# A change to a kernel

A Trainium2 kernel in raw Bass. Each change is traced through the code before it is run; then its result is given, and at the end why.

## The inputs

From the reference program:

~~~python
D_MODEL = 2048
BATCH = 1
SEQ = 256
DEPTH = 1
DEC_BATCH = 8
DEC_SEQ = 4
PAST_LEN = 256
PAGE_SIZE = 128
D_MIX = D_MODEL
CONV_CH = D_MIX // 2
CONV_W = 31
N_HEADS = 8
HEAD_DIM = (D_MIX - CONV_CH) // N_HEADS
ATT_W = N_HEADS * HEAD_DIM
ROT_DIM = HEAD_DIM // 4
ROPE_THETA = 500000.0
WINDOWS = (128, 512, 2048)
DILATIONS = (1, 4, 16)
Q_BLOCK = 128
WIN_MAX = max(WINDOWS)
ATT_SCALE = HEAD_DIM ** -0.5
IN_COLS = 2 * CONV_CH + 3 * ATT_W
N_ADA = 6
PEER_HEADS = 8
PEER_NKEYS = 128
PEER_DK = 128
PEER_TOPK = 16
N_EXPERTS = PEER_NKEYS * PEER_NKEYS
TOK_BLOCK = 128
EPS = 1e-6
kernel_name = 'hymba_conformer_dilated_peer_decode_step'
_drawn_inputs = setup_inputs
def setup_inputs(seed: int = 0) -> dict:
    key = jax.random.key(seed)
    ks = jax.random.split(key, 24)
    def nrm(k, shape, scale):
        return jax.random.normal(k, shape, jnp.float32) * scale
    lw = min(WIN_MAX, PAST_LEN)
    return {
        'x_prompt': nrm(ks[0], (BATCH, SEQ, D_MODEL), 1.0),
        'x_sample': nrm(ks[1], (DEC_BATCH, DEC_SEQ, D_MODEL), 1.0),
        'cache_k': nrm(ks[2], (DEPTH, DEC_BATCH, lw, N_HEADS, HEAD_DIM), 1.0),
        'cache_v': nrm(ks[3], (DEPTH, DEC_BATCH, lw, N_HEADS, HEAD_DIM), 1.0),
        'state_conv': nrm(ks[4], (DEPTH, DEC_BATCH, CONV_W - 1, CONV_CH), 0.5),
        'c_prompt': nrm(ks[5], (BATCH, D_MODEL), 1.0),
        'c_sample': nrm(ks[6], (DEC_BATCH, D_MODEL), 1.0),
        'w_ada': nrm(ks[7], (DEPTH, D_MODEL, N_ADA * D_MODEL), 0.1 * D_MODEL ** -0.5),
        'b_ada': nrm(ks[8], (DEPTH, N_ADA * D_MODEL), 0.01),
        'norm1_g': 1.0 + nrm(ks[9], (DEPTH, D_MODEL), 0.02),
        'w_in': nrm(ks[10], (DEPTH, D_MODEL, IN_COLS), D_MODEL ** -0.5),
        'conv_w': nrm(ks[11], (DEPTH, CONV_W, CONV_CH), CONV_W ** -0.5),
        'conv_b': nrm(ks[12], (DEPTH, CONV_CH), 0.01),
        'conv_ln_g': 1.0 + nrm(ks[13], (DEPTH, CONV_CH), 0.02),
        'conv_ln_b': nrm(ks[14], (DEPTH, CONV_CH), 0.01),
        'attn_out_g': 1.0 + nrm(ks[15], (DEPTH, N_HEADS, HEAD_DIM), 0.02),
        'w_out': nrm(ks[16], (DEPTH, D_MIX, D_MODEL), D_MIX ** -0.5),
        'norm2_g': 1.0 + nrm(ks[17], (DEPTH, D_MODEL), 0.02),
        'peer_wq': nrm(ks[18], (DEPTH, D_MODEL, PEER_HEADS * 2 * PEER_DK), D_MODEL ** -0.5),
        'peer_keys': nrm(ks[19], (DEPTH, PEER_HEADS, 2, PEER_NKEYS, PEER_DK), PEER_DK ** -0.5),
        'peer_u': nrm(ks[20], (DEPTH, N_EXPERTS, D_MODEL), D_MODEL ** -0.5),
        'peer_v': nrm(ks[21], (DEPTH, N_EXPERTS, D_MODEL), PEER_HEADS ** -0.5),
        'final_g': 1.0 + nrm(ks[22], (D_MODEL,), 0.02),
    }
def setup_inputs(seed=0):
    import zlib
    import numpy as np
    out = dict(_drawn_inputs(seed))
    spreads = {}
    factors = {'conv_b': 3.907,
     'conv_ln_g': 25.892,
     'conv_ln_b': 52.957,
     'final_g': 22.194,
     'attn_out_g': 18.397,
     'norm2_g': 14.639}
    for name, (base, spread) in spreads.items():
        noise = np.random.default_rng([zlib.crc32(name.encode()), seed]).standard_normal(out[name].shape)
        drawn = base * np.exp(spread * noise) if base else spread * noise
        out[name] = jnp.asarray(drawn.astype(out[name].dtype))
    for name, factor in factors.items():
        out[name] = (out[name] * factor).astype(out[name].dtype)
    return out
~~~

## The kernel

This version passes the check below. Parts that the changes do not touch are left out, as marked.

~~~python
from contextlib import ExitStack
import concourse.bass as bass
from concourse import mybir
F32 = mybir.dt.float32
F32R = mybir.dt.float32r
BF16 = mybir.dt.bfloat16
U32 = mybir.dt.uint32
ALU = mybir.AluOpType
ACT = mybir.ActivationFunctionType
AX_X = mybir.AxisListType.X
P = 128
D = 2048
KC = D // P
SEQ = 256
DB, DS = 8, 4
TS = DB * DS
T = SEQ + TS
NC = 1 + DB
# ... lines 19 to 21 left out
CT = 8
# ... lines 23 to 27 left out
H = 8
# ... lines 29 to 47 left out
UNIT = 1024
# ... lines 49 to 51 left out
ADA_FIRST = 8
ADA_MID = 8
ADA_MIXER = 4
ADA_BEFORE = ADA_FIRST + ADA_MID
ADA_LAST = ADA_TILES - ADA_BEFORE - ADA_MIXER
MID_QUAD = 2
Q_GLU = 0
Q_QKV = Q_GLU + CT
Q_OUT = Q_QKV + 12
Q_WQ = Q_OUT + KC // 2
Q_PEER = Q_WQ + KC // 2
CW = 32
# ... lines 64 to 80 left out
JOBS = [(0, 0), (0, 1), (1, 0), (2, 0), (3, 0), (1, 1), (4, 0), (5, 0), (6, 0), (7, 0)]
# ... lines 82 to 87 left out
V_LNG, V_LNB, V_CB, V_AG = 48, 56, 64, 72
V_CW = 80
V_ADA = V_CW + CT * CONV_W
V_N = V_ADA + N_ADA * KC
# ... lines 92 to 97 left out
def layer_kernel(nc, xT_d, cT_d, glu0_d, w_ada_d, w_in_d, w_out_d, w_q_d, keys_d, u_d, v_d, u_rows, v_rows, ck_d, cv_d,
# ... lines 99 to 112 left out
    hi = [sb(f"hi{s}", [P, UNIT], F32R) for s in range(4)]
    lo = [sb(f"lo{s}", [P, UNIT], F32R) for s in range(4)]
# ... lines 115 to 117 left out
    act_hi, act_lo = act_hl[:, :, 0, :], act_hl[:, :, 1, :]
    x_at = base[0]
    xT = sb("xT", [P, KC, T])
    mods_at = base[0]
    mods = sb("mods", [P, N_ADA * KC, NC])
    vecs = sb("vecs", [P, V_N])
# ... lines 124 to 128 left out
    m_g2 = sb("m_g2", [P, KC, NC])
    m_g5 = sb("m_g5", [P, KC, NC])
    tmp_s = sb("tmp_s", [P, 2, TS])
# ... lines 132 to 141 left out
    conv_y = at("conv_y", [P, CT, T], F32, zone + 17920)
# ... lines 143 to 155 left out
    head_inv = at("head_inv", [H, T], F32, zone + 27136)
    head_rows = at("head_rows", [H, H, P], F32, zone + 67072)
# ... lines 158 to 162 left out
    oT = qkvT[:, 2 * H:3 * H, :]
# ... lines 164 to 223 left out
    with ExitStack() as ctx:
        def sem(name):
            return ctx.enter_context(nc.semaphore(name))
        zb = ctx.enter_context(nc.psum_tensor("zb", [P, 4, 512], F32))
        vb = ctx.enter_context(nc.psum_tensor("vb", [P, 4, 512], F32))
# ... lines 229 to 233 left out
        lo_ready = sem("lo_ready")
        unit_used = sem("unit_used")
        z_free = sem("z_free")
# ... lines 237 to 249 left out
        row_turned = sem("row_turned")
        mods_ready = sem("mods_ready")
# ... lines 252 to 256 left out
        h_hi = sem("h_hi")
        h_half = sem("h_half")
        h_split = sem("h_split")
# ... lines 260 to 298 left out
        inv_spread = sem("inv_spread")
        o_normed = sem("o_normed")
        x1_step = sem("x1_step")
        x1_tile = sem("x1_tile")
# ... lines 303 to 354 left out
        def load(sp, q, s, dst_src):
            sp.wait_ge(lo_ready, 4 * q + s + 1)
            if isinstance(q, int) and q in tiles_before:
                sp.wait_ge(ada_used, 8 * tiles_before[q] - 8 + s + 1)
            if isinstance(q, int) and q == Q_PEER:
                sp.wait_ge(ahead_used, s + 1)
            sp.dma_start(raw[s][:, :] if dst_src[0] is None else dst_src[0], dst_src[1]).then_inc(raw_in[s], 16)
        def split_hi(act, q, s):
            act.wait_ge(raw_in[s], 16 * q + 16)
            act.wait_ge(unit_used, 4 * q + s + 1)
            if isinstance(q, int) and q in tiles_before:
                act.wait_ge(ada_used, 8 * tiles_before[q] - 4 + s + 1)
            if isinstance(q, int) and q == Q_PEER:
                act.wait_ge(ahead_used, 2 * AHEAD - 8 + s + 1)
            act.activation(hi[s][:, :], raw[s][:, :], ACT.Copy).then_inc(hi_ready, 1)
        def split_lo(dve, q, s):
            dve.wait_ge(hi_ready, 4 * q + s + 1)
            if isinstance(q, int) and q == Q_PEER:
                dve.wait_ge(ahead_used, 2 * AHEAD - 4 + s + 1)
            if isinstance(q, int) and q == Q_OUT:
# ... lines 375 to 387 stand in the diff
                    w_h, w_l = hi[s][:, j * P:(j + 1) * P], lo[s][:, j * P:(j + 1) * P]
                    pe.matmul(zb[:, bank, 0:T], w_h, act_hi[:, k, :], start=(k == 0), stop=False)
                    pe.matmul(zb[:, bank, 0:T], w_h, act_lo[:, k, :], start=False, stop=False)
                    last = pe.matmul(zb[:, bank, 0:T], w_l, act_hi[:, k, :], start=False, stop=(k == KC - 1))
                last.then_inc(unit_used, 1)
        @block.sync
        def _(sp):
            def load_ada(slots, n, waits):
                for k in range(8):
                    if waits:
                        sp.wait_ge(ada_used, 8 * n - 8 + k + 1)
                    sp.dma_start(slots[k][:, :], w_ada_d[n, k]).then_inc(tile_here[k], 16)
            def load_ada_beside(n0, count, q):
                for k in range(8):
                    if k < 4:
                        sp.wait_ge(lo_ready, 4 * q + k + 1)
                    else:
                        sp.wait_ge(unit_used, 4 * q + k - 3)
# ... lines 406 to 418 stand in the diff
            with sp.Fori(1, ADA_FIRST - 1) as n:
                load_ada(ada_first, n, True)
            load_in(0)
            load_ada(ada_first, ADA_FIRST - 1, True)
            for j in range(CT + 12):
# ... lines 424 to 426 left out
                if 0 <= h < 2 * ADA_MID:
                    for k in range(4):
                        sp.wait_ge(ada_used, 8 * ADA_FIRST + (4 * h - 3 + k if h else 0))
                        u = 4 * (h % 2) + k
# ... lines 431 to 440 stand in the diff
                        sp.wait_ge(ada_used, 8 * n - 8 + k + 1)
                    sp.dma_start(ada_last[k][:, :], w_ada_d[n, k]).then_inc(tile_here[k], 16)
            load_proj(Q_WQ, KC // 2, w_q_d)
            for u in range(2 * AHEAD):
                k = ahead_slot(u)
                if u < 4:
                    sp.wait_ge(lo_ready, 4 * Q_PEER + u + 1)
                elif u < 12:
                    sp.wait_ge(unit_used, 4 * Q_PEER + u % 4 + 1)
                else:
                    sp.wait_ge(ahead_used, u - 7)
                sp.dma_start(ahead_in[k][:, :], u_d[u // 2][:, UNIT * (u % 2):UNIT * (u % 2 + 1)]) \
                    .then_inc(first_in[u] if u < 4 else tile_here[u % 8], 16)
            def load_u(q, i2):
                for s in range(4):
                    load(sp, q, s, (None, u_d[i2 + s // 2][:, UNIT * (s % 2):UNIT * (s % 2 + 1)]))
# ... lines 457 to 473 left out
        def _(pool):
            pool.memset(c_wide[:, :, :], 0.0).then_inc(zero_ready, 1)
            pool.wait_ge(x_in, 16)
            pool.tensor_tensor(sq[:, :, :], xT[:, :, :], xT[:, :, :], ALU.mult).then_inc(sq_ready, 1)
            pool.wait_ge(vecs_in, 16)
            pool.wait_ge(mods_ready, ADA_FIRST + 2)
            with pool.Fori(0, CT) as ct:
# ... lines 481 to 486 left out
                pool.tensor_tensor(out, window, taps, ALU.mult).then_inc(prod_step, 1)
# ... lines 488 to 493 left out
                pool.tensor_tensor(conv_y[:, bass.ds(ct, 1), SEQ:T].rearrange("p c t -> p t c"), prod[:, :, 0:1],
                                   prod[:, :, 1:2], ALU.add).then_inc(conv_s_done, 1)
                pool.wait_ge(conv_s_done, ct + 1)
            pool.wait_ge(z_half, CT)
            pool.dma_start(conv_out, glu[:, :, SEQ:GW]).then_inc(hist_out, 16)
# ... lines 499 to 506 left out
            pool.wait_ge(unit_used, 4 * Q_OUT + 4)
# ... lines 508 to 516 left out
            for n in range(4, 32):
                if n in (8, 16):
                    g = n // 16
                    if g:
                        pool.wait_ge(score_ready, JOBS.index((0, 1)) + 1)
# ... lines 522 to 525 left out
            pool.wait_ge(prob_ready, len(JOBS))
            pool.dma_start(keysT[:, :, :], keys_d).then_inc(keys_in, 16)
            pool.wait_ge(h_split, 3)
            pool.dma_start(spill_d, xT[:, :, :].rearrange("p k t -> p (k t)")).then_inc(spilled, 16)
# ... lines 530 to 585 left out
            pool.wait_ge(y_out, 16 * 4)
        @block.scalar
        def _(act):
# ... lines 589 to 594 stand in the diff
                act.activation(rs[:, :], total, ACT.Sqrt, bias=eps, scale=1.0 / n).then_inc(root_ready, 1)
            for dst, src, arrived in ((cT[:, :, :], cT_d, c_in), (xT[:, :, :], xT_d, x_in),
                                      (consts[:, :], consts_d, consts_in), (vecs[:, :], vecs_d, vecs_in)):
                act.dma_start(dst, src).then_inc(arrived, 16)
            act.sem_inc(z_free, 4)
            act.sem_inc(row_copied, 2)
            act.sem_inc(g_copied, 2)
            act.wait_ge(c_in, 16)
            act.wait_ge(zero_ready, 1)
            act.activation(c_wide[:, :, 0:NC], cT[:, :, :], ACT.Silu).then_inc(silu_done, 1)
            def ada_out(n, b):
                act.wait_ge(row_turned, n + 1)
                act.wait_ge(ada_used, 8 * n + 8)
                rows = zb[:, b, :] if small_bank(n) is zb else vb[:, 1 + b, :]
                act.activation(ada_row[b][:, :], rows, ACT.Copy).then_inc(row_copied, 1)
            def first_tile(n, b):
                ada_out(n, b)
            def normed_hi(c, done, scale, shift):
# ... lines 613 to 618 left out
                act.activation(act_hi[:, 4 * c:4 * c + 4, :], hF[:, 4 * c:4 * c + 4, :], ACT.Copy).then_inc(h_hi, 1)
# ... lines 620 to 633 left out
            quad_hi(Q_GLU)
            first_tile(ADA_FIRST - 1, 1)
# ... lines 636 to 638 left out
            act.wait_ge(mods_ready, ADA_FIRST + 2)
            def mid_row(j):
                h = j - MID_QUAD
                if 0 <= h < 2 * ADA_MID and h % 2:
# ... lines 643 to 649 stand in the diff
            for j in range(12):
                if j < 11:
                    quad_hi(Q_QKV + 1 + j)
                else:
                    act.wait_ge(unit_used, 4 * Q_OUT + 4)
                pair = zb[:, 2 * (j % 2):2 * (j % 2) + 2, 0:T]
                act.activation(qkvT[:, 2 * j:2 * j + 2, :], pair, ACT.Copy).then_inc(qkv_evac, 1)
                mid_row(CT + j)
            for g in range(6):
                n = TOK_TILES[g // 2][1]
                act.wait_ge(v_turned, g + 1)
                act.activation(v_tok[0:n, g // 2, 512 * (g % 2):512 * (g % 2) + 512], vb[0:n, g % 4, :], ACT.Copy) \
                    .then_inc(v_copied, 1)
            act.wait_ge(ln_centred, 1)
            act.activation(sq_ln[:, :, :], conv_y[:, :, :], ACT.Square).then_inc(ln_sq, 1)
# ... lines 665 to 674 left out
            def probs_out(n):
# ... lines 676 to 679 left out
                if sample:
# ... lines 681 to 683 left out
                    act.activation(pT[0:TS, 256:384], vb[0:TS, 2, 256:384], ACT.Copy).then_inc(pT_ready, 1)
                else:
                    act.activation(pT[:, :], vb[:, 2, 0:384], ACT.Copy).then_inc(pT_ready, 1)
            def attention_out(n):
                g, sample = JOBS[n]
                if sample:
                    act.wait_ge(o_rows, g + 1)
                    act.activation(o_row[:, :], vb[:, 3, 256:384], ACT.Copy).then_inc(o_rows_copied, 1)
                act.wait_ge(o_ready, n + 1)
                if sample:
                    act.activation(oT[:, 4 * g:4 * g + 4, SEQ:T],
                                   vb[:, 3, 256:384].rearrange("p (h t) -> p h t", h=4), ACT.Copy) \
                        .then_inc(o_copied, 1)
                else:
                    act.activation(oT[:, g, 0:SEQ], vb[:, 3, 0:256], ACT.Copy).then_inc(o_copied, 1)
            def ada_step(k):
                if k % 2:
                    ada_out(ADA_BEFORE + k // 2, k // 2 % 2)
            exps(0)
            root(zb[:, 1, 0:T], CT * P, ln_sqsum, 1)
            for n in range(len(JOBS)):
# ... lines 705 to 708 left out
                for k in ada[1:2]:
                    ada_step(k)
                if n + 1 < len(JOBS):
# ... lines 712 to 717 stand in the diff
                        last = act.activation(conv_y[:, ct, :], conv_y[:, ct, :], ACT.Silu,
                                              bias=vecs[:, V_LNB + ct:V_LNB + ct + 1],
                                              scale=vecs[:, V_LNG + ct:V_LNG + ct + 1])
                    last.then_inc(ln_out, 1)
                if n == SILU_JOBS + 1:
                    act.wait_ge(ln_out, SILU_JOBS)
                    act.activation(act_hi[:, 0:CT, :], conv_y[:, :, :], ACT.Copy).then_inc(h_hi, 1)
# ... lines 725 to 740 stand in the diff
                n, b = ADA_BEFORE + ADA_MIXER + k, k % 2
                act.wait_ge(row_turned, n + 3)
                for c in range(4):
                    last = act.activation(m_g5[:, 4 * k + c, :], vb[:, 3, 64 * b + NC * c:64 * b + NC * c + NC],
                                          ACT.Identity, bias=vecs[:, V_ADA + 4 * n + c:V_ADA + 4 * n + c + 1])
                last.then_inc(mods_ready, 1)
            for j in range(KC // 2):
                if j > 1 and j % 2:
                    last_mods(j // 2 - 1)
                if j < KC // 2 - 1:
                    split_hi(act, Q_OUT + 2 + j, 0)
                act.wait_ge(x1_tile, j + 2)
                act.activation(hF[:, 2 * j:2 * j + 2, :], xT[:, 2 * j:2 * j + 2, :], ACT.Square).then_inc(sq_ready, 1)
                if j < KC // 2 - 1:
                    for s in range(1, 4):
                        split_hi(act, Q_OUT + 2 + j, s)
# ... lines 757 to 762 left out
            act.wait_ge(h_split, 3)
            def score_copy(j):
# ... lines 765 to 767 left out
                act.activation(s_q[j % 2][:, :, :], vb[:, j % 2, :].rearrange("p (k d) -> p k d", k=4), ACT.Copy) \
                    .then_inc(s_copied, 1)
            for j in range(KC // 2):
                b = j % 2
                if j == 2:
                    act.wait_ge(spilled, 16)
                    act.wait_ge(hs_turned, 1)
                    for b2 in range(2):
                        act.activation(h_rows[b2][:, :, :], vb[:, 2 * b2:2 * b2 + 2, :], ACT.Copy).then_inc(hs_copied, 1)
                    for r in (0, NGT):
# ... lines 778 to 784 stand in the diff
                    last_mods(ADA_LAST - 1)
                act.activation(qpT[:, 2 * j:2 * j + 2, :], zb[:, 2 * b:2 * b + 2, 0:T], ACT.Copy).then_inc(qp_copied, 1)
                if j >= 2:
# ... lines 788 to 791 left out
            act.activation(s_s[:, :, :], vb[:, 3, :].rearrange("p (k d) -> p k d", k=4), ACT.Copy).then_inc(s_copied, 1)
# ... lines 793 to 796 left out
            def picks_out(tt):
                t0, n = TOK_TILES[tt]
                act.wait_ge(picks_turned, tt + 1)
                for c, dst in enumerate((i1T, i2T, gT)):
                    act.activation(dst[:, t0:t0 + n], zb[:, 2, c * P:c * P + n], ACT.Copy) \
                        .then_inc(picks_copied, 1)
            def ahead_out(i):
                act.wait_ge(ahead_used, 2 * i + 2)
                act.activation(gl_ahead[:, i, :], zb[:, i % 2, 0:ND], ACT.Gelu).then_inc(ahead_gelu, 1)
# ... lines 806 to 819 left out
            def gate_block(blk, b, first):
# ... lines 821 to 823 left out
                for k in range(4):
# ... lines 825 to 828 left out
                    act.activation(out, rows, ACT.Copy).then_inc(g_copied, 1)
# ... lines 830 to 839 left out
            def round_w(e, pp, par):
                out = w_first[par] if pp == 0 else w_rest[pp - 1]
                act.wait_ge(w_mid, e + 1)
                act.activation(out[:, :, 0, :], w_f[:, :, :], ACT.Copy).then_inc(w_hi_done, 1)
            def weigh_hi(g, pp, par):
# ... lines 845 to 848 left out
                act.activation(out[:, :, 0, :], w_f[:, :, :], ACT.Copy).then_inc(w_hi_done, 1)
            def keep_sums():
                act.activation(ys[:, :], vb[:, 2, :], ACT.Copy).then_inc(ys_copied, 1)
            def beside(n):
# ... lines 853 to 858 left out
                if n == token_unit(TS - 1) + 5:
                    act.wait_ge(ys_turned, 1)
                    act.activation(y_kept[:, :, :].rearrange("p k t -> p (k t)"), vb[:, 2, :], ACT.Copy).then_inc(ys_kept, 1)
# ... lines 862 to 908 left out
        def _(pe):
            pe.sem_inc(unit_used, 4)
            pe.sem_inc(row_turned, 2)
            pe.sem_inc(g_ready, 2)
# ... lines 913 to 933 left out
            def turn_row(n, b):
                pe.wait_ge(row_copied, n + 3)
                pe.wait_ge(mods_ready, n + 2)
                bank = small_bank(n)
                for c in range(4):
                    at_c = 64 * b + NC * c
                    last = pe.matmul(bank[:, 3, at_c:at_c + NC], ada_row[b][:, c * P:(c + 1) * P], sel,
# ... lines 941 to 948 left out
            pe.wait_ge(sq_ready, 1)
            channel_sum(vb[:, 2, 0:T], sq, KC, stat_ready)
            for n in range(1, ADA_FIRST):
# ... lines 952 to 962 stand in the diff
                if 2 <= h <= 2 * ADA_MID and h % 2 == 0:
                    turn_row(ADA_FIRST + h // 2 - 1, (h // 2 - 1) % 2)
            pe.wait_ge(masks_in, 16)
            pe.wait_ge(qkv_evac, KV_PAIRS)
            pe.wait_ge(mods_ready, ADA_BEFORE + 2)
# ... lines 968 to 975 left out
            for i in range(4):
                if i == 1:
                    pe.wait_ge(v_copied, 6)
                elif i >= 2:
# ... lines 980 to 1065 left out
            channel_sum(zb[:, 1, 0:T], sq_ln, CT, ln_sqsum)
            pe.wait_ge(root_ready, 2)
            for n in range(len(JOBS)):
                ada, more = ada_steps(n), n + 1 < len(JOBS)
# ... lines 1070 to 1078 left out
                mix_values(n, 0)
                for k in ada[2:3]:
                    ada_step(k)
                mix_values(n, 1)
# ... lines 1083 to 1100 stand in the diff
                pe.wait_ge(sq_ready, j + 2)
                for k in range(2):
                    done = pe.matmul(vb[:, 0, 0:T], ones, hF[:, bass.ds(2 * j + k, 1), :], start=(first and k == 0),
                                     stop=(last and k == 1))
# ... lines 1105 to 1120 stand in the diff
                    pe.wait_ge(s_copied, j - 1)
                for hp in range(2 * j, 2 * j + 2):
                    for tt in range(2):
                        at_hp = NK * (2 * tt + hp % 2)
                        pe.matmul(vb[:, j % 2, at_hp:at_hp + NK], qpT[:, hp, P * tt:P * tt + P], keysT[:, hp, :],
                                  start=True, stop=True)
# ... lines 1127 to 1135 stand in the diff
                for r in (0, NGT):
                    last = pe.matmul(vb[r:r + NGT, k // 4, P * (k % 4):P * (k % 4) + P], hF[:, k, ND:T], ident,
                                     start=True, stop=True)
            last.then_inc(hs_turned, 1)
            pe.wait_ge(keys_in, 16)
            q_pair(2)
# ... lines 1142 to 1144 left out
            for j in range(3, KC // 2):
                q_pair(j)
# ... lines 1147 to 1192 left out
            def u_quad(q, p, pp, n=None):
                for s in range(4):
# ... lines 1195 to 1197 left out
                    pe.wait_ge(lo_ready, 4 * q + s + 5)
                    for j in range(8):
                        k = 8 * (s % 2) + j
                        w_h, w_l = hi[s][:, j * P:(j + 1) * P], lo[s][:, j * P:(j + 1) * P]
# ... lines 1202 to 1206 left out
                    last.then_inc(unit_used, 1)
                    if n is not None:
                        beside(n + s)
            def v_unit(q, g, c, par):
                s, bank = c % 4, c % 2
                pe.wait_ge(vb_free, KC * g + c + 1)
                pe.wait_ge(lo_ready, 4 * q + s + 5)
# ... lines 1214 to 1221 left out
                last.then_inc(unit_used, 1)
# ... lines 1223 to 1280 left out
            for k in range(KC):
                if k % 4 == 0:
                    pe.wait_ge(sq_ready, KC // 2 + 2 + k // 4)
                last = pe.matmul(zb[:, 0, 0:T], ones, sq[:, k, :], start=(k == 0), stop=(k == KC - 1))
            last.then_inc(stat_ready, 1)
        @block.vector
        def _(dve):
# ... lines 1288 to 1290 left out
                return ins.then_inc(dve_step, 1)
            def settle():
                dve.wait_ge(dve_step, steps[0])
# ... lines 1294 to 1299 stand in the diff
                settle()
            def batches(ap):
                return ap[:, :, SEQ:T].rearrange("p k (b s) -> p k b s", b=DB)
            def normed_samples(c, scale, shift):
                h = batches(hF[:, 4 * c:4 * c + 4, :])
                mark(dve.tensor_tensor(h, h, scale[:, 4 * c:4 * c + 4, 1:NC].unsqueeze(3).to_broadcast([P, 4, DB, DS]),
                                       ALU.mult))
                settle()
                dve.tensor_tensor(h, h, shift[:, :, 1:NC].unsqueeze(3).to_broadcast([P, 4, DB, DS]), ALU.add) \
                    .then_inc(h_ready, 1)
            def normed_lo(c, done, hi_done):
                dve.wait_ge(h_ready, done + c + 1)
                dve.wait_ge(h_hi, hi_done + c + 1)
                last = part_lo(4 * c, 4 * c + 4, hF[:, 4 * c:4 * c + 4, :])
                if c % 2:
                    last.then_inc((h_half, h_split)[c // 2], 1)
            def part_lo(k0, k1, src):
                return dve.tensor_tensor(act_lo[:, k0:k1, :], src, act_hi[:, k0:k1, :].bitcast(F32), ALU.subtract)
            dve.sem_inc(lo_ready, 4)
            dve.sem_inc(mods_ready, 2)
            dve.sem_inc(glu_ready, 1)
            dve.sem_inc(rope_done, 1)
            dve.sem_inc(vb_free, 2)
            dve.sem_inc(z_sum, 2)
            dve.sem_inc(x1_tile, 1)
            dve.wait_ge(vecs_in, 16)
            def take_mods(n, b):
                dve.wait_ge(row_turned, n + 3)
                dve.tensor_tensor(mods[:, bass.ds(4 * n, 4), :],
                                  small_bank(n)[:, 3, 64 * b:64 * b + 4 * NC].rearrange("p (c r) -> p c r", c=4),
                                  vecs[:, bass.ds(V_ADA + 4 * n, 4)].unsqueeze(2).to_broadcast([P, 4, NC]),
                                  ALU.add).then_inc(mods_ready, 1)
# ... lines 1332 to 1334 left out
            def first_norm(c):
                ks = slice(4 * c, 4 * c + 4)
                dve.wait_ge(mods_ready, 2 * c + 4)
# ... lines 1338 to 1370 left out
            def mid_mods(j):
                h = j - MID_QUAD - 1
                if 2 <= h <= 2 * ADA_MID and h % 2 == 0:
                    take_mods(ADA_FIRST + h // 2 - 1, (h // 2 - 1) % 2)
            dve.wait_ge(glu0_in, 16)
            taps = [(ct, w, len(turn)) for turn in CONV_TURNS for w in range(CONV_W) for ct in turn]
            def convolve(n0, n1):
                for n in range(n0, n1):
                    ct, w, turn = taps[n]
                    out = conv_y[:, ct, 0:SEQ]
                    window = glu[:, ct, w:w + SEQ]
                    tap = vecs[:, V_CW + CONV_W * ct + w:V_CW + CONV_W * ct + w + 1]
                    if w == 0:
                        dve.tensor_scalar(out, window, tap, vecs[:, V_CB + ct:V_CB + ct + 1], ALU.mult, ALU.add) \
                            .then_inc(conv_step, 1)
                    else:
                        dve.wait_ge(conv_step, n - turn + 1)
                        dve.scalar_tensor_tensor(out, window, tap, out, ALU.mult, ALU.add).then_inc(conv_step, 1)
# ... lines 1389 to 1395 stand in the diff
                                  sig[:, 0:SEQ].unsqueeze(1), ALU.mult).then_inc(z_half, 1)
                new = row[:, :, GW_P:GW].rearrange("p c (b w) -> p (c b) w", b=DB)[:, :, HIST:GW_S]
                dve.tensor_tensor(new, zb[:, 2 * b, SEQ:T].rearrange("p (b s) -> p b s", b=DB),
                                  sig[:, SEQ:T].rearrange("p (b s) -> p b s", b=DB), ALU.mult) \
                    .then_inc(glu_ready, 1)
                dve.wait_ge(glu_ready, j + 2)
                dve.sem_inc(z_free, 2)
# ... lines 1403 to 1405 left out
            first = CONV_IN_GLU * (CT - 3)
            for j in range(12):
                mid_mods(CT + j)
                if j < 11:
                    quad_lo(Q_QKV + 1 + j)
                dve.wait_ge(qkv_evac, j + 1)
                dve.sem_inc(z_free, 2)
                convolve(first + (len(taps) - first) * j // 12, first + (len(taps) - first) * (j + 1) // 12)
            dve.wait_ge(conv_s_done, CT)
# ... lines 1415 to 1420 left out
            for i in range(4):
# ... lines 1422 to 1424 left out
                dve.tensor_tensor(r_t[:, :, :], (zb, vb)[i % 2][0:ROT, :, 0:T], sin, ALU.mult).then_inc(rope_step, 1)
                dve.tensor_tensor(rows, rows, cos, ALU.mult).then_inc(rope_step, 1)
                dve.wait_ge(rope_step, 2 * i + 2)
                dve.tensor_tensor(rows, rows, r_t[:, :, :], ALU.add).then_inc(rope_done, 1)
# ... lines 1429 to 1433 left out
            def front(n):
# ... lines 1435 to 1439 left out
                dve.scalar_tensor_tensor(sc[n % 2][:, 0:width], vb[:, n % 2, 0:width], SCALE,
                                         masks[:, neg:neg + width], ALU.mult, ALU.add).then_inc(masked, 1)
# ... lines 1442 to 1446 left out
            def back(n):
# ... lines 1448 to 1450 left out
                for c0, c1, c in JOB_COLS[sample]:
                    col = small[:, 6 * n + c + 2:6 * n + c + 3]
                    mark(dve.tensor_tensor_reduce(ex[n % 2][:, c0:c1], ex[n % 2][:, c0:c1],
                                                  masks[:, cnt + c0:cnt + c1], 1.0, 0.0, ALU.mult, ALU.add, col))
# ... lines 1455 to 1458 left out
                for c0, c1, c in JOB_COLS[sample]:
                    last = dve.tensor_scalar(ex[n % 2][:, c0:c1], ex[n % 2][:, c0:c1],
                                             small[:, 6 * n + c + 4:6 * n + c + 5], None, ALU.mult)
# ... lines 1462 to 1464 left out
            dve.tensor_tensor(conv_y[:, :, :], conv_y[:, :, :], over(rs[:, :], CT), ALU.mult).then_inc(ln_z, 1)
            def ada_step(k):
                if k and k % 2 == 0:
                    take_mods(ADA_BEFORE + k // 2 - 1, (k // 2 - 1) % 2)
            for n in range(len(JOBS)):
                ada = ada_steps(n)
# ... lines 1471 to 1476 stand in the diff
                    front(n + 1)
                for k in ada[2:4]:
# ... lines 1479 to 1520 stand in the diff
                ks = slice(4 * c, 4 * c + 4)
                mark(dve.tensor_tensor(hF[:, ks, :], xT[:, ks, :], over(rs[:, :], 4), ALU.mult))
# ... lines 1523 to 1530 stand in the diff
                settle()
                for r, row in rows:
                    dve.max_index(si_u[:, row, 0:8], sv[:, row, 0:8], src[:, r, :])
# ... lines 1534 to 1545 left out
            for j in range(KC // 2):
# ... lines 1547 to 1550 left out
                if j == 2:
                    for b2 in range(2):
                        dve.wait_ge(hs_copied, b2 + 1)
                        rest = h_rows[b2][NGT:ROWS, :, :]
# ... lines 1555 to 1561 stand in the diff
                best_keys(j)
            dve.wait_ge(s_copied, KC // 2 + 1)
            best_rows([(r, 32 + r) for r in range(4)], s_s, KC // 2)
            mark(dve.tensor_copy(io16[:, :], consts[:, K_IO16:K_IO16 + TOPK]))
            for tt, hn in enumerate(TOPK_HEADS):
# ... lines 1567 to 1569 left out
                mark(dve.tensor_tensor(cand[:, 0:hn, 0:16], first[:, :, 0:1].to_broadcast([P, hn, TOPK]), second, ALU.add))
                mark(dve.tensor_tensor(cand[:, 0:hn, 16:72].rearrange("n h (a b) -> n h a b", a=7),
                                       first[:, :, 1:8].unsqueeze(3).to_broadcast([P, hn, 7, 8]),
                                       second[:, :, 0:8].unsqueeze(2).to_broadcast([P, hn, 7, 8]), ALU.add))
                mark(dve.tensor_tensor(cand[:, 0:hn, 72:80], first[:, :, 8:16], second[:, :, 0:1].to_broadcast([P, hn, 8]),
                                       ALU.add))
# ... lines 1576 to 1630 left out
            dve.wait_ge(mods_ready, ADA_TILES + 2)
# ... lines 1632 to 1646 left out
            def add_halves(q, p, pp):
                b = pp % 2
                dve.wait_ge(unit_used, 4 * q + 8)
                halves = zb[:, 2 * b:2 * b + 2, 0:2 * ND].rearrange("p e (h t) -> p e t h", h=2)
                dve.tensor_reduce(zs[b][:, :, :], halves, AX_X, ALU.add).then_inc(z_sum, 1)
            def weigh(e, pp, par, gates_wait):
# ... lines 1653 to 1660 left out
                if pp == 0 and gates_wait is None:
# ... lines 1662 to 1665 left out
                dve.tensor_tensor(w_f[:, :, :].rearrange("p e (b t) -> p e b t", t=TB),
                                  values.rearrange("p e (b t) -> p e b t", t=TB), gates, ALU.mult).then_inc(w_mid, 1)
# ... lines 1668 to 1681 left out
            def column(t):
# ... lines 1683 to 1685 left out
                dve.tensor_scalar(w_col[t % 2][:, :], iota[:, 0:TS], consts[:, K_IOTA + t % TS:K_IOTA + t % TS + 1],
                                  w_s[:, t:t + 1], ALU.is_equal, ALU.mult).then_inc(w_col_ready, 1)
            def beside(n):
# ... lines 1689 to 1695 left out
                for i in batches_at(n, 6):
                    dve.wait_ge(hid_gelu, i + 1)
                    dve.tensor_tensor(w_s[:, 8 * i:8 * i + 8], hid_s[:, 8 * i:8 * i + 8],
                                      gT[:, ND + 8 * i:ND + 8 * i + 8], ALU.mult).then_inc(w_s_ready, 1)
# ... lines 1700 to 1718 left out
            def add_sums(q, g, c):
                dve.wait_ge(unit_used, 4 * q + c % 4 + 5)
                dve.tensor_tensor(acc[:, c, :, :], acc[:, c, :, :],
                                  vb[:, c % 2, 0:2 * ND].rearrange("p (h t) -> p h t", h=2), ALU.add).then_inc(vb_free, 1)
# ... lines 1723 to 1776 left out
            for c in range(KC):
# ... lines 1778 to 1780 left out
                dve.wait_ge(unit_used, 4 * q + c % 4 + 5)
# ... lines 1782 to 1788 left out
                if c % 4 == 3:
                    dve.wait_ge(vb_free, KC * (NG - 1) + c + 3)
                    dve.sem_inc(x2_ready, 1)
# ... lines 1792 to 1798 left out
def kernel(**a):
# ... lines 1800 to 1820 left out
    vecs = np.zeros((P, V_N), np.float32)
# ... lines 1822 to 1830 left out
    consts[:, K_SEL:K_SEL + NC] = np.tile(np.eye(CW, NC), (P // CW, 1))
# ... lines 1832 to 1877 left out
~~~

## The check

Each version is built for the chip and then run in the instruction-level simulator with its race detector on. The run must end, and the outputs must be finite and agree with the reference within bounds. A version can fail by a data race, a semaphore race, a deadlock, NaN or inf, wrong values, a read of memory that it has not written, or a refusal by the build. The simulator fills memory that was never written with NaN and refuses most reads of bytes that still belong to an earlier tile.

## Change 1, to the kernel above

~~~diff
--- before.py
+++ after.py
@@ -375,13 +375,25 @@
                 dve.wait_ge(cache_used, 25 + s)
             dve.tensor_tensor(lo[s][:, :], raw[s][:, :], hi[s][:, :].bitcast(F32), ALU.subtract) \
                 .then_inc(lo_ready, 1)
-        def project(pe, q, parity, tile=None, both_halves=None):
+        def open_unit(pe, q0, half, s, tile):
+            if half == 0:
+                pe.wait_ge(z_free, tile + s + 1)
+            pe.wait_ge(lo_ready, 4 * (q0 + half) + s + 5)
+            for j in range(8):
+                k = 8 * half + j
+                w_h, w_l = hi[s][:, j * P:(j + 1) * P], lo[s][:, j * P:(j + 1) * P]
+                pe.matmul(zb[:, s, 0:T], w_h, act_hi[:, k, :], start=(k == 0), stop=False)
+                pe.matmul(zb[:, s, 0:T], w_h, act_lo[:, k, :], start=False, stop=False)
+                last = pe.matmul(zb[:, s, 0:T], w_l, act_hi[:, k, :], start=False, stop=(k == KC - 1))
+            last.then_inc(unit_used, 1)
+        def open_quad(pe, q0, half, tile):
+            for s in range(4):
+                open_unit(pe, q0, half, s, tile)
+        def project(pe, q, parity, tile):
             for s in range(4):
                 bank = 2 * parity + s // 2
-                if s % 2 == 0 and tile is not None:
+                if s % 2 == 0:
                     pe.wait_ge(z_free, tile + s // 2 + 1)
-                if s % 2 and both_halves is not None:
-                    pe.wait_ge(h_split, both_halves)
                 pe.wait_ge(lo_ready, 4 * q + s + 5)
                 for j in range(8):
                     k = 8 * (s % 2) + j
@@ -406,13 +418,19 @@
                     sp.dma_start(ada_in[k][:, :], w_ada_d[n0, k]).then_inc(tile_here[k], 16)
                 with sp.Fori(1, count) as n:
                     load_ada(ada_in, n + n0, True)
+            def load_opening(q0, half, w_d):
+                for s in range(4):
+                    load(sp, q0 + half, s, (None, w_d[s][:, UNIT * half:UNIT * (half + 1)]))
             def load_proj(q0, count, w_d):
-                for s in range(4):
-                    load(sp, q0, s, (None, w_d[s // 2][:, UNIT * (s % 2):UNIT * (s % 2 + 1)]))
-                with sp.Fori(1, count) as j:
+                load_opening(q0, 0, w_d)
+                load_opening(q0, 1, w_d)
+                with sp.Fori(2, count) as j:
                     for s in range(4):
                         load(sp, q0 + j, s, (None, w_d[2 * j + s // 2][:, UNIT * (s % 2):UNIT * (s % 2 + 1)]))
             def load_in(j):
+                if j < 2:
+                    load_opening(Q_GLU, j, w_in_d)
+                    return
                 for s in range(4):
                     load(sp, Q_GLU + j, s, (None, w_in_d[2 * j + s // 2][:, UNIT * (s % 2):UNIT * (s % 2 + 1)]))
             load_ada(ada_first, 0, False)
@@ -431,10 +449,13 @@
                         sp.dma_start(ada_mid[k][:, :], w_ada_d[ADA_FIRST + h // 2, u]).then_inc(tile_here[u], 16)
             load_ada_beside(ADA_BEFORE, ADA_MIXER, Q_OUT)
             for j in range(KC // 2):
-                for s in range(4):
-                    load(sp, Q_OUT + j, s, (None, w_out_d[2 * j + s // 2][:, UNIT * (s % 2):UNIT * (s % 2 + 1)]))
                 if j == 0:
-                    sp.wait_ge(inv_spread, 1)
+                    load_opening(Q_OUT, 0, w_out_d)
+                    load_opening(Q_OUT, 1, w_out_d)
+                    sp.wait_ge(inv_spread, 2)
+                elif j > 1:
+                    for s in range(4):
+                        load(sp, Q_OUT + j, s, (None, w_out_d[2 * j + s // 2][:, UNIT * (s % 2):UNIT * (s % 2 + 1)]))
                 n = ADA_BEFORE + ADA_MIXER + j // 2
                 for k in range(4 * (j % 2), 4 * (j % 2) + 4):
                     if j >= 2:
@@ -589,6 +610,16 @@
             def quad_hi(q):
                 for s in range(4):
                     split_hi(act, q, s)
+            def two_hi(q, s):
+                for i in range(s, s + 2):
+                    split_hi(act, q, i)
+            def next_hi(q0, j):
+                if j < 2:
+                    if j == 0:
+                        quad_hi(q0 + 1)
+                    two_hi(q0 + 2, 2 * j)
+                else:
+                    quad_hi(q0 + 1 + j)
             eps = consts[:, K_EPS:K_EPS + 1]
             def root(total, n, ready, k):
                 act.wait_ge(ready, k)
@@ -643,7 +674,7 @@
                     ada_out(ADA_FIRST + h // 2, h // 2 % 2)
             for j in range(CT):
                 b = j % 2
-                quad_hi(Q_GLU + 1 + j)
+                next_hi(Q_GLU, j)
                 act.wait_ge(glu_ready, j + 1)
                 act.activation(sig[:, :], zb[:, 2 * b + 1, 0:T], ACT.Sigmoid).then_inc(sig_ready, 1)
                 mid_row(j)
@@ -712,6 +743,8 @@
                     exps(n + 1)
                 for k in ada[2:3]:
                     ada_step(k)
+                if n == len(JOBS) - 2:
+                    split_hi(act, Q_OUT, 0)
                 if 0 < n <= SILU_JOBS:
                     act.wait_ge(ln_z, 1)
                     for ct in range(CT * (n - 1) // SILU_JOBS, CT * n // SILU_JOBS):
@@ -725,16 +758,21 @@
                 attention_out(n)
                 for k in ada[3:4]:
                     ada_step(k)
+                if n == len(JOBS) - 2:
+                    split_hi(act, Q_OUT, 1)
             act.wait_ge(o_copied, len(JOBS))
             act.activation(sq_at[:, :, :], oT, ACT.Square).then_inc(o_sq, 1)
             act.activation(head_rows[:, :, :], ident[0:H, 0:H].unsqueeze(2).to_broadcast([H, H, P]), ACT.Copy)
-            quad_hi(Q_OUT)
+            two_hi(Q_OUT, 2)
             act.wait_ge(o_sum, 1)
             act.activation(head_inv[:, :], vb[0:H, 0, 0:T], ACT.Sqrt, bias=eps[0:H], scale=1.0 / E) \
                 .then_inc(root_ready, 1)
-            act.wait_ge(o_normed, 1)
-            act.activation(act_hi[:, CT:KC, :], oT, ACT.Copy).then_inc(h_hi, 1)
-            quad_hi(Q_OUT + 1)
+            two_hi(Q_OUT + 1, 0)
+            for half in range(2):
+                act.wait_ge(o_normed, half + 1)
+                act.activation(act_hi[:, CT + 4 * half:CT + 4 * half + 4, :], oT[:, 4 * half:4 * half + 4, :], ACT.Copy) \
+                    .then_inc(h_hi, 1)
+            two_hi(Q_OUT + 1, 2)
             act.wait_ge(h_split, 2)
             act.wait_ge(k_out_done, 16)
             def last_mods(k):
@@ -778,7 +816,7 @@
                         last = act.activation(pick[r:r + NGT, :], ident[r:r + NGT, r:r + NGT], ACT.Copy)
                     last.then_inc(hs_copied, 1)
                 if j < KC // 2 - 1:
-                    quad_hi(Q_WQ + 1 + j)
+                    next_hi(Q_WQ, j)
                 else:
                     act.wait_ge(unit_used, 4 * Q_PEER + 4)
                 if j == 1:
@@ -952,11 +990,14 @@
                 first_tile(n, n % 2, False)
             turn_row(ADA_FIRST - 1, 1)
             pe.wait_ge(h_half, 1)
-            for j in range(CT + 12):
-                if j < CT:
-                    project(pe, Q_GLU + j, j % 2, 2 * j, 1)
-                else:
-                    project(pe, Q_GLU + j, j % 2, 2 * j)
+            for s in range(4):
+                if s == 3:
+                    pe.wait_ge(mods_ready, ADA_FIRST + 2)
+                open_unit(pe, Q_GLU, 0, s, 0)
+            pe.wait_ge(h_split, 1)
+            open_quad(pe, Q_GLU, 1, 0)
+            for j in range(2, CT + 12):
+                project(pe, Q_GLU + j, j % 2, 2 * j)
                 h = j - MID_QUAD
                 if 0 <= h < 2 * ADA_MID:
                     ada_quad(ada_mid * 2, ADA_FIRST + h // 2, h // 2 % 2, h % 2)
@@ -1083,18 +1124,26 @@
                 for k in ada[3:4]:
                     ada_step(k)
             turn_row(ADA_BEFORE + ADA_MIXER - 1, 1)
+            def out_unit(half, s):
+                open_unit(pe, Q_OUT, half, s, 2 * (CT + 12))
+            pe.wait_ge(mods_ready, ADA_BEFORE + ADA_MIXER + 2)
+            pe.wait_ge(h_half, 2)
+            out_unit(0, 0)
             pe.wait_ge(o_sq, 1)
-            pe.wait_ge(mods_ready, ADA_BEFORE + ADA_MIXER + 2)
             for h in range(H):
                 window = K_HEAD + H - 1 - h
                 last = pe.matmul(vb[0:H, 0, 0:T], consts[:, window:window + H], sq_at[:, h, :], start=(h == 0),
                                  stop=(h == H - 1))
             last.then_inc(o_sum, 1)
+            out_unit(0, 1)
             pe.wait_ge(inv_ready, 1)
-            for h in range(H):
-                last = pe.matmul((zb if h < 4 else vb)[:, h % 4, 0:T], head_rows[:, h, :], head_inv[:, :],
-                                 start=True, stop=True)
-            last.then_inc(inv_spread, 1)
+            for half in range(2):
+                if half:
+                    pe.wait_ge(o_normed, 1)
+                for h in range(4 * half, 4 * half + 4):
+                    last = pe.matmul(vb[:, h % 4, 0:T], head_rows[:, h, :], head_inv[:, :], start=True, stop=True)
+                last.then_inc(inv_spread, 1)
+                out_unit(0, 2 + half)
             def out_pair(j, b):
                 project(pe, Q_OUT + j, b, 2 * (CT + 12) + 2 * j)
             def square_sum(j, first, last):
@@ -1105,16 +1154,20 @@
                 return done
             pe.wait_ge(h_split, 2)
             for j in range(KC // 2):
-                out_pair(j, j % 2)
+                if j < 2:
+                    out_unit(1, 2 * j)
+                    out_unit(1, 2 * j + 1)
+                else:
+                    out_pair(j, j % 2)
                 if j:
                     square_sum(j - 1, j == 1, False)
                 ada_quad(ada_last, ADA_BEFORE + ADA_MIXER + j // 2, j // 2 % 2, j % 2)
                 if j % 2 == 0 and j:
                     turn_row(ADA_BEFORE + ADA_MIXER + j // 2 - 1, (j // 2 - 1) % 2)
             square_sum(KC // 2 - 1, False, True).then_inc(stat_ready, 1)
-            pe.wait_ge(h_half, 2)
+            pe.wait_ge(h_half, 3)
             def q_pair(j):
-                project(pe, Q_WQ + j, j % 2, 2 * (CT + 12 + KC // 2) + 2 * j, 3)
+                project(pe, Q_WQ + j, j % 2, 2 * (CT + 12 + KC // 2) + 2 * j)
             def key_scores(j):
                 pe.wait_ge(qp_copied, j + 1)
                 if j >= 2:
@@ -1127,9 +1180,10 @@
                     last = pe.matmul(vb[TS * (hp // 4):TS * (hp // 4) + TS, 3, NK * (hp % 4):NK * (hp % 4) + NK],
                                      qpT[:, hp, SEQ:T], keysT[:, hp, :], start=True, stop=True)
                 last.then_inc(s_ready, 1)
-            q_pair(0)
+            open_quad(pe, Q_WQ, 0, 2 * (CT + 12 + KC // 2))
             turn_row(ADA_TILES - 1, 1)
-            q_pair(1)
+            pe.wait_ge(h_split, 3)
+            open_quad(pe, Q_WQ, 1, 2 * (CT + 12 + KC // 2))
             pe.wait_ge(h_ready, 8)
             pe.wait_ge(mods_ready, ADA_TILES + 2)
             for k in range(KC):
@@ -1294,6 +1348,16 @@
             def quad_lo(q):
                 for s in range(4):
                     split_lo(dve, q, s)
+            def two_lo(q, s):
+                for i in range(s, s + 2):
+                    split_lo(dve, q, i)
+            def next_lo(q0, j):
+                if j < 2:
+                    if j == 0:
+                        quad_lo(q0 + 1)
+                    two_lo(q0 + 2, 2 * j)
+                else:
+                    quad_lo(q0 + 1 + j)
             def inverse_rms(k):
                 dve.wait_ge(root_ready, k)
                 mark(dve.reciprocal(rs[:, :], rs[:, :]))
@@ -1389,7 +1453,7 @@
             for j in range(CT):
                 b = j % 2
                 mid_mods(j)
-                quad_lo(Q_GLU + 1 + j)
+                next_lo(Q_GLU, j)
                 dve.wait_ge(sig_ready, j + 1)
                 row = glu[:, j:j + 1, :]
                 dve.tensor_tensor(row[:, :, HIST:GW_P], zb[:, 2 * b:2 * b + 1, 0:SEQ],
@@ -1471,6 +1535,8 @@
                 for k in ada[0:1]:
                     ada_step(k)
                 back(n)
+                if n == len(JOBS) - 1:
+                    two_lo(Q_OUT, 0)
                 for k in ada[1:2]:
                     ada_step(k)
                 if n + 1 < len(JOBS):
@@ -1479,42 +1545,52 @@
                     ada_step(k)
                 if n == SILU_JOBS + 1:
                     dve.wait_ge(h_hi, 5)
-                    part_lo(0, CT, conv_y[:, :, :])
+                    part_lo(0, CT, conv_y[:, :, :]).then_inc(h_half, 1)
             take_mods(ADA_BEFORE + ADA_MIXER - 1, 1)
             dve.wait_ge(mods_ready, ADA_BEFORE + ADA_MIXER + 2)
             scale_rows(m_a2, 4, V_G2)
             gate_rows(m_g2, 2)
-            quad_lo(Q_OUT)
+            two_lo(Q_OUT, 2)
             dve.wait_ge(root_ready, 3)
             dve.reciprocal(head_inv[:, :], head_inv[:, :]).then_inc(inv_ready, 1)
-            dve.wait_ge(inv_spread, 1)
-            for h in range(H):
-                last = dve.scalar_tensor_tensor(oT[:, h, :], oT[:, h, :], vecs[:, V_AG + h:V_AG + h + 1],
-                                                (zb if h < 4 else vb)[:, h % 4, 0:T], ALU.mult, ALU.mult)
-            last.then_inc(o_normed, 1)
-            dve.wait_ge(h_hi, 6)
-            dve.wait_ge(o_normed, 1)
-            part_lo(CT, KC, oT).then_inc(h_split, 1)
-            with dve.Fori(0, KC // 4) as m:
+            for half in range(2):
+                split_lo(dve, Q_OUT + 1, half)
+                dve.wait_ge(inv_spread, half + 1)
+                for h in range(4 * half, 4 * half + 4):
+                    last = dve.scalar_tensor_tensor(oT[:, h, :], oT[:, h, :], vecs[:, V_AG + h:V_AG + h + 1],
+                                                    vb[:, h % 4, 0:T], ALU.mult, ALU.mult)
+                last.then_inc(o_normed, 1)
+            for half in range(2):
+                dve.wait_ge(h_hi, 6 + half)
+                dve.wait_ge(o_normed, 1 + half)
+                last = part_lo(CT + 4 * half, CT + 4 * half + 4, oT[:, 4 * half:4 * half + 4, :])
+            last.then_inc(h_split, 1)
+            two_lo(Q_OUT + 1, 2)
+            def residual(j, b, used):
+                dve.wait_ge(unit_used, used)
+                for t in range(2):
+                    gate = m_g2[:, bass.ds(2 * j + t, 1), 0]
+                    x = xT[:, bass.ds(2 * j + t, 1), 0:SEQ]
+                    dve.scalar_tensor_tensor(x, zb[:, 2 * b + t:2 * b + t + 1, 0:SEQ], gate, x, ALU.mult, ALU.add)
+                dve.wait_ge(x1_tile, j + 1)
+                for t in range(2):
+                    gate = m_g2[:, bass.ds(2 * j + t, 1), 1:NC].rearrange("p k b -> p (k b)")
+                    last = dve.tensor_tensor(tmp_s[:, t, :].rearrange("p (b s) -> p b s", b=DB),
+                                             zb[:, 2 * b + t, SEQ:T].rearrange("p (b s) -> p b s", b=DB),
+                                             gate.unsqueeze(2).to_broadcast([P, DB, DS]), ALU.mult)
+                last.then_inc(x1_step, 1)
+                dve.wait_ge(x1_step, j + 1)
+                dve.sem_inc(z_free, 2)
+                x = xT[:, bass.ds(2 * j, 2), SEQ:T]
+                dve.tensor_tensor(x, x, tmp_s[:, :, :], ALU.add).then_inc(x1_tile, 1)
+            residual(0, 0, 4 * (Q_OUT + 1) + 6)
+            quad_lo(Q_OUT + 2)
+            residual(1, 1, 4 * (Q_OUT + 1) + 8)
+            with dve.Fori(1, KC // 4) as m:
                 for b in range(2):
                     j = 2 * m + b
                     quad_lo(Q_OUT + 1 + j)
-                    dve.wait_ge(unit_used, 4 * (Q_OUT + j) + 8)
-                    for t in range(2):
-                        gate = m_g2[:, bass.ds(2 * j + t, 1), 0]
-                        x = xT[:, bass.ds(2 * j + t, 1), 0:SEQ]
-                        dve.scalar_tensor_tensor(x, zb[:, 2 * b + t:2 * b + t + 1, 0:SEQ], gate, x, ALU.mult, ALU.add)
-                    dve.wait_ge(x1_tile, j + 1)
-                    for t in range(2):
-                        gate = m_g2[:, bass.ds(2 * j + t, 1), 1:NC].rearrange("p k b -> p (k b)")
-                        last = dve.tensor_tensor(tmp_s[:, t, :].rearrange("p (b s) -> p b s", b=DB),
-                                                 zb[:, 2 * b + t, SEQ:T].rearrange("p (b s) -> p b s", b=DB),
-                                                 gate.unsqueeze(2).to_broadcast([P, DB, DS]), ALU.mult)
-                    last.then_inc(x1_step, 1)
-                    dve.wait_ge(x1_step, j + 1)
-                    dve.sem_inc(z_free, 2)
-                    x = xT[:, bass.ds(2 * j, 2), SEQ:T]
-                    dve.tensor_tensor(x, x, tmp_s[:, :, :], ALU.add).then_inc(x1_tile, 1)
+                    residual(j, b, 4 * (Q_OUT + j) + 8)
             dve.wait_ge(x1_tile, KC // 2 + 1)
             inverse_rms(4)
             for c in range(4):
@@ -1523,8 +1599,8 @@
                 settle()
                 normed_samples(c, m_a2, mods[:, 3 * KC + 4 * c:3 * KC + 4 * c + 4, :])
                 if c:
-                    normed_lo(c - 1, 4, 6)
-            normed_lo(3, 4, 6)
+                    normed_lo(c - 1, 4, 7)
+            normed_lo(3, 4, 7)
             def best_rows(rows, src, k):
                 for r, row in rows:
                     mark(dve.max(sv[:, row, 0:8], src[:, r, :]))
@@ -1555,7 +1631,7 @@
                         dve.tensor_tensor(rest, vb[NGT:ROWS, 2 * b2:2 * b2 + 2, :], rest.bitcast(F32), ALU.subtract) \
                             .then_inc(hs_split, 1)
                 if j < KC // 2 - 1:
-                    quad_lo(Q_WQ + 1 + j)
+                    next_lo(Q_WQ, j)
                 dve.wait_ge(qp_copied, j + 1)
                 dve.sem_inc(z_free, 2)
             for j in range(KC // 2 - 2, KC // 2):
~~~

### Trace

1. Hunks in diff order.
- `open_unit`/`open_quad` add half-K units on zb banks 0-3; `project` loses its optional arguments.
- `load_opening`, `load_proj` and `load_in` reorder weight halves.
- The Q_OUT load loop now waits `inv_spread` 2.
- ACT gets `two_hi` and `next_hi`; the GLU and WQ loops use them.
- Jobs loop: `split_hi(Q_OUT, 0)` and `(Q_OUT, 1)` at n=8. The tail has two `h_hi` increments.
- PE: GLU opening, Q_OUT opening around o_sum and inv_spread, spread only in vb, WQ opening.
- DVE: `two_lo`, `next_lo`, `two_lo(Q_OUT, 0)` at n=9, a new `h_half` increment, a split o_normed, `residual`, and `normed_lo(..., 4, 7)`.

2. Do the halves load the right bytes? Before, pair j used `w_d[2j + s//2]`, half `s % 2`, banks `2*parity + s//2`. So banks 0-3 took columns 0-3 over pairs 0 and 1. Now q0 loads `w_d[s]` half 0 and q0+1 loads `w_d[s]` half 1, and bank s gets k=0..7, then 8..15. `start` is true at k=0 only and `stop` at k=15. Four groups stand open, one per bank, and the Trainium skill's PSUM page confines a first-flag clear to its own bank. The mapping agrees.

3. Can GLU's consumer read a bank before its second half? ACT at j=0 runs `quad_hi(q0+1)`, then `two_hi(q0+2, 0)`, whose last wait is `unit_used` 4(q0+2)+2. With the 4 primed that means q0's four units plus two of q0+1, so banks 0 and 1 are complete. At j=1 `two_hi(q0+2, 2)` waits 4(q0+2)+4, so banks 2 and 3 are complete. At j=2 `quad_hi(q0+3)` waits for all of q0+2. DVE reads after `sig_ready`. Closed, and the WQ loop has the same arithmetic.

4. Does GLU's opening overwrite live zb data? `z_free` is primed to 4 and the waits are 1..4. `turn_row(7)` may place rows in `small_bank(7)[:, 3]`; at s==3 PE waits `mods_ready` 10, which is 2 primed plus tiles 0..7, hence `take_mods(7)` has read. Banks 0 and 1: `turn_row(7)` waits `row_copied` 10, that is 2 plus all eight copies. The half-0 operands are covered by `h_half` 1 and half 1 by `h_split` 1. Closed.

5. `z_free` further on. After 20 GLU/QKV pairs it is 4+40=44; `out_unit` waits 41..44. After residual(0) it is 46 and project(Q_OUT+2) waits 45 and 46 on banks 0 and 1. After all eight residuals it is 60; the WQ opening waits 57..60, banks 0 and 1 at 57 and 58, which residual(6) gives, and banks 2 and 3 at 59 and 60, which residual(7) gives. Each wait names the right bank's reader.

6. Does Q_OUT's early half collide with mixer data in zb? Row copies of tiles 16..19 are finished because `turn_row(19)` waits `row_copied` 22, and its columns are read because `mods_ready` 22 is waited before `out_unit(0, 0)`. The LN sum in zb 1 is behind `root_ready` 2. Half 0 reads act 0..7, the conv part, and `h_half` 2 follows its hi (`h_hi` 5) and lo. Half 1 reads the attention part after `h_split` 2.

7. Spread banks. Half 0 writes vb 0-3 after `inv_ready`, which follows ACT's Sqrt read of vb 0. The last attention output in vb 3 was copied before `o_sq`. Half 1 rewrites the same banks behind `o_normed` 1, incremented by the last of four DVE reads on a FIFO engine. square_sum in vb 0 comes after `h_split` 2, which follows `o_normed` 2. Closed.

8. Cycle among PE, ACT and DVE at the opening? The order runs:
- lo(Q_OUT,0) and (Q_OUT,1) in job 9, then out_unit(0,0).
- o_sum, then Sqrt, then out_unit(0,1).
- ACT hi(Q_OUT+1,0) and (Q_OUT+1,1) wait for those two units.
- DVE's `inv_ready` precedes `split_lo(Q_OUT+1, 0)`, so PE reaches inv_spread 1 and out_unit(0,2).
- DVE o_normed 1, PE inv_spread 2 and out_unit(0,3), DVE o_normed 2.
- ACT h_hi 6 and 7, then hi(Q_OUT+1,2) and (Q_OUT+1,3), whose units are done.
- DVE h_split 2, then the last two lo.

Every wait has an earlier producer. `hi_ready` and `lo_ready` still rise in (q, s) order.

9. Can ACT at n=8 block? `split_hi(Q_OUT, 0)` waits the ada count of tile 19 where Q_OUT is in `tiles_before`: 8·20−4+1=157. If PE's last ada step sat in job 9 behind probabilities from ACT, this would be a cycle. The body of `ada_steps` is left out, so the placement is undecided here. Up to four steps per job for eight steps over ten jobs leaves room for them to end by job 8. Nothing printed shows a cycle. The lo slots wait `cache_used` 25+s; both sample jobs, n=1 and n=5, are long past at n=9.

10. Residual counts. residual(0) waits 4(Q_OUT+1)+6, i.e. half 0 plus two half-1 units; residual(1) waits +8. ACT j=0 takes hi(Q_OUT+2,0) after half-1 unit 0, then `x1_tile` 2, given by residual(0) before `quad_lo(Q_OUT+2)`. PE reaches out_unit(1,3) after ada_quad at j=0, whose SP loads need only inv_spread 2. The Fori m=1 gives j=2: quad_lo(Q_OUT+3) and used 4(Q_OUT+2)+8. m=3 ends with j=7: quad_lo(Q_WQ). tmp_s reuse waits `x1_tile` j+1. Correct.

11. Renumbered semaphores. `h_hi`: 4 (first norm), 5 (conv), 6 and 7 (attention), then 8..11, matching `normed_lo(c, 4, 7)`. `h_half`: 1, 2, 3, and PE waits 3 before WQ. `h_split` stays 1, 2, 3. `inv_spread` 2 in SP guards ada_last until head_rows and head_inv are wholly read, no weaker than before.

12. WQ: `turn_row(23)` falls between the halves, but its rows go to vb 3 (`last_mods` reads vb), so the open zb groups are intact. `load_proj` starts its Fori at 2 after two openings, so raw_in counts of 16q+16 hold. hs_turned comes after the opening and ACT needs it only at j=2. Operands keep their dtypes and memories, so no new engine rule is touched.

13. Weighing: no printed line yields a race or a wrong number. The riskiest access is Q_OUT's early half in zb, closed by `pe.wait_ge(mods_ready, ADA_BEFORE + ADA_MIXER + 2)` and `h_half` 2. The residue is a possible deadlock through the unseen job schedule. The forecast is a pass.

Verdict before the run: it passes the check (chance of passing: 83 in 100).

### Result

The version passed the check. It also gave the right result on a Trainium2 chip.

## Why change 1 passed

A near version failed with a data race:

~~~text
PsumBankConflict: PSUM bank conflict (core 0): PE WRITE(zb) and the earlier DVE READ(zb) both use PSUM bank 3, partitions 0-31, and nothing orders them: the earlier instruction is DVE instruction #26 and engine PE is only synchronized with DVE instructions through #25.
Prior Instruction I-20016 : DVE TensorTensor wait:S[row_turned]>=10 out=[dt.float32@mods_71_set+252:[[864, 128], [1, 36]]] in=[dt.float32@zb_set+1600:[[2048, 128], [1, 36]], dt.float32@vecs_72_set+356:[[424, 128], [1, 4], [0, 9]]] op=AluOpType.add  update:S[mods_ready]++1
[cut]
~~~

From that version to this one:

~~~diff
--- before.py
+++ after.py
@@ -450,11 +450,11 @@
             load_ada_beside(ADA_BEFORE, ADA_MIXER, Q_OUT)
             for j in range(KC // 2):
-                if j < 2:
-                    load_opening(Q_OUT, j, w_out_d)
-                else:
+                if j == 0:
+                    load_opening(Q_OUT, 0, w_out_d)
+                    load_opening(Q_OUT, 1, w_out_d)
+                    sp.wait_ge(inv_spread, 2)
+                elif j > 1:
                     for s in range(4):
                         load(sp, Q_OUT + j, s, (None, w_out_d[2 * j + s // 2][:, UNIT * (s % 2):UNIT * (s % 2 + 1)]))
-                if j == 0:
-                    sp.wait_ge(inv_spread, 2)
                 n = ADA_BEFORE + ADA_MIXER + j // 2
                 for k in range(4 * (j % 2), 4 * (j % 2) + 4):
@@ -991,5 +991,8 @@
             turn_row(ADA_FIRST - 1, 1)
             pe.wait_ge(h_half, 1)
-            open_quad(pe, Q_GLU, 0, 0)
+            for s in range(4):
+                if s == 3:
+                    pe.wait_ge(mods_ready, ADA_FIRST + 2)
+                open_unit(pe, Q_GLU, 0, s, 0)
             pe.wait_ge(h_split, 1)
             open_quad(pe, Q_GLU, 1, 0)
~~~

The place where the near version broke is the GLU opening. Before the change, the projection first wrote bank 3 of `zb` in pair 1, after pair 0's odd unit had waited on `h_split`. `open_unit` now reaches bank 3 at s=3 of the first half, with only `h_half` 1, `z_free` 4 and `lo_ready` 8 waited for. None of these names the reader of tile 7's turned row.

The near version's message names that pair. `mods+252` is 4·7·9, so the DVE instruction is `take_mods` for tile 7. `zb+1600` is 3·512+64, its columns in bank 3. PE was ordered with DVE only through #25, and this read is #26. The PE write is likely the s=3 unit of `open_quad(pe, Q_GLU, 0, 0)`.

The passing version waits `pe.wait_ge(mods_ready, ADA_FIRST + 2)` at s == 3. That is 10: 2 primed plus tiles 0 to 7, reached only when the read has completed. The read needs `row_turned` 10, which `turn_row(ADA_FIRST - 1, 1)` gives earlier on PE, so that dependency closes no cycle.

The rule comes from the message, and the Trainium skill's PSUM page agrees: two engines on one bank and quadrant must be ordered even when their columns differ, and on silicon a collision is an error.

The trace in hindsight. Step 4 decided it: it tied `turn_row(7)` to `small_bank(7)[:, 3]`, counted `mods_ready` 10 as 2 plus eight tiles, and placed the wait before bank 3's write. Its "may place rows" is settled by the message, since tile 7's row is in `zb`. Step 13 ranked the early half of Q_OUT as riskier, but the near run broke at GLU.

Step 9 rested on left-out lines, the body of `ada_steps` and the contents of `tiles_before`; the pass settles its doubt about a deadlock for this build, and the separate chip run gave the right result.

To carry over. When a reordered opening reaches a PSUM bank earlier than before, list every other engine's last access to that bank, other columns included, and check that a wait before the first new write covers that access.
